# A change to a kernel

A Trainium2 kernel in Tile for eight cores. Each change is traced through the code before it is run; then its result is given, and at the end why.

## The inputs

From the reference program:

~~~python
D_MODEL = 2048
BATCH = 1
SEQ = 256
DEPTH = 1
GRID_W = 64
N_DIFF_HEADS = 8
DIFF_QK_DIM = 64
DIFF_V_DIM = 2 * DIFF_QK_DIM
DIFF_QK_COLS = N_DIFF_HEADS * 2 * DIFF_QK_DIM
DIFF_WIDTH = N_DIFF_HEADS * DIFF_V_DIM
Q_BLOCK = 128
N_NA_HEADS = 8
NA_HEAD_DIM = 128
NA_WIDTH = N_NA_HEADS * NA_HEAD_DIM
NA_KR_MAX = 8
NA_KC = 16
NA_SPAN = 2 * NA_KC
IN_COLS = 2 * DIFF_QK_COLS + DIFF_WIDTH + 3 * NA_WIDTH + 2 * D_MODEL
D_FF = 5632
CONV_W = 3
LN_EPS = 1e-5
RMS_EPS = 1e-5
DEEPNORM_ALPHA = (2.0 * DEPTH) ** 0.25
DEEPNORM_BETA = (8.0 * DEPTH) ** -0.25
kernel_name = "hybrid_diffattn_natten_convffn_deepnorm"
_drawn_inputs = setup_float32
def setup_float32(seed: int = 0) -> dict:
    key = jax.random.key(0)
    ks = jax.random.split(key, 21)
    f32 = jnp.float32
    n = lambda k, shape, s: jax.random.normal(k, shape, f32) * s
    L = DEPTH
    return {
        "x": jax.random.normal(ks[0], (BATCH, SEQ, D_MODEL), f32),
        "w_in": n(ks[1], (L, D_MODEL, IN_COLS), D_MODEL ** -0.5),
        "b_in": n(ks[2], (L, IN_COLS), 0.02),
        "lam_q1": n(ks[3], (L, DIFF_QK_DIM), 0.1),
        "lam_k1": n(ks[4], (L, DIFF_QK_DIM), 0.1),
        "lam_q2": n(ks[5], (L, DIFF_QK_DIM), 0.1),
        "lam_k2": n(ks[6], (L, DIFF_QK_DIM), 0.1),
        "subln_g": 1.0 + n(ks[7], (L, DIFF_V_DIM), 0.02),
        "rpb": n(ks[8], (L, N_NA_HEADS, 2 * NA_KR_MAX - 1, 2 * NA_KC - 1), 0.02),
        "w_branch_a": n(ks[9], (L, DIFF_WIDTH, D_MODEL), DIFF_WIDTH ** -0.5),
        "w_branch_b": n(ks[10], (L, NA_WIDTH, D_MODEL), NA_WIDTH ** -0.5),
        "w_out": n(ks[11], (L, D_MODEL, D_MODEL), DEEPNORM_BETA * D_MODEL ** -0.5),
        "ln1_g": 1.0 + n(ks[12], (L, D_MODEL), 0.02),
        "ln1_b": n(ks[13], (L, D_MODEL), 0.02),
        "w_up": n(ks[14], (L, D_MODEL, 2 * D_FF), D_MODEL ** -0.5),
        "conv_w": n(ks[15], (L, CONV_W, 2 * D_FF), CONV_W ** -0.5),
        "conv_b": n(ks[16], (L, 2 * D_FF), 0.02),
        "w_down": n(ks[17], (L, D_FF, D_MODEL), DEEPNORM_BETA * D_FF ** -0.5),
        "ln2_g": 1.0 + n(ks[18], (L, D_MODEL), 0.02),
        "ln2_b": n(ks[19], (L, D_MODEL), 0.02),
    }
def setup_float32(seed=0):
    import zlib
    import numpy as np
    out = dict(_drawn_inputs(seed))
    spreads = {}
    factors = {'lam_q1': 8.0,
     'lam_k1': 6.632,
     'lam_q2': 34.297,
     'lam_k2': 3.084,
     'subln_g': 8.0,
     'rpb': 64.0,
     'ln1_g': 2.77,
     'conv_b': 6.401,
     'ln2_g': 8.067,
     'ln2_b': 8.287,
     'ln1_b': 6.197}
    for name, (base, spread) in spreads.items():
        noise = np.random.default_rng([zlib.crc32(name.encode()), seed]).standard_normal(out[name].shape)
        drawn = base * np.exp(spread * noise) if base else spread * noise
        out[name] = __import__('jax').numpy.asarray(drawn.astype(out[name].dtype))
    for name, factor in factors.items():
        out[name] = (out[name] * factor).astype(out[name].dtype)
    return out
def setup_inputs():
    return {k: jnp.asarray(v).astype(jnp.bfloat16) for k, v in setup_float32(0).items()}
~~~

## The kernel

This version passes the check below.

~~~python
import contextlib
import math
import ml_dtypes
import numpy as np
import concourse.bass as bass
import concourse.tile as tile
from concourse import mybir
F32 = mybir.dt.float32
BF16 = mybir.dt.bfloat16
ACT = mybir.ActivationFunctionType
ALU = mybir.AluOpType
AX = mybir.AxisListType
ALL = ("core_a", "core_b", "hbm")
ALPHA = 2.0 ** 0.25
LAMBDA_INIT = 0.8 - 0.6 * math.exp(0.0)
EPS = 1e-5
SEGS = ((0, 128), (128, 128))
DEPTH = 3
ENGINES = {
    mybir.EngineType.PE,
    mybir.EngineType.DVE,
    mybir.EngineType.Activation,
    mybir.EngineType.Pool,
    mybir.EngineType.SP,
}
GROUPS = [list(range(8))]
def input_shard_spec():
    return {
        "x": (None, None, ALL),
        "ln1_g": (None, ALL),
        "ln1_b": (None, ALL),
        "w_branch_a": (None, None, ALL),
        "w_branch_b": (None, None, ALL),
        "w_out": (None, None, ALL),
        "w_down": (None, None, ALL),
        "ln2_g": (None, ALL),
        "ln2_b": (None, ALL),
    }
P_SLOPE, P_QSCALE, P_LAM, P_RMS, P_GAIN, P_GAIN1 = 0, 2, 4, 5, 6, 7
def _consts():
    p = np.arange(128)
    ident = np.eye(128)
    q = np.arange(256).reshape(2, 128)
    k = np.arange(256)
    alib = -np.abs(q[:, :, None] - k[None, None, :]).transpose(1, 0, 2).reshape(128, 512)
    c = p % 64
    kc = k % 64
    start = np.clip(c - 8, 0, 48)
    valid = (kc[None, :] >= start[:, None]) & (kc[None, :] < start[:, None] + 16)
    mask = np.where(valid, 0.0, -1e30)
    flip = np.zeros((128, 128))
    for rr in range(2):
        for j in range(64):
            flip[rr * 64 + j, rr * 64 + 63 - j] = 1.0
    tables = np.stack(
        [np.concatenate([alib, 0 * flip], axis=1), np.concatenate([mask, mask, flip], axis=1)]
    )
    par = np.zeros((8, 128, 8))
    for r in range(8):
        kind, i = r % 2, r // 2
        if kind == 0:
            par[r, :, P_SLOPE] = 2.0 ** -(2 * i + 1)
            par[r, :, P_SLOPE + 1] = 2.0 ** -(2 * i + 2)
            par[r, 0:64, P_QSCALE] = 0.125
            par[r, 64:128, P_QSCALE + 1] = 0.125
            par[r, :, P_LAM] = 1.0
            par[r, :, P_RMS] = -0.5
            par[r, :, P_GAIN] = 1.0 - LAMBDA_INIT
        else:
            par[r, :, P_SLOPE : P_SLOPE + 2] = 1.0
            par[r, :, P_QSCALE] = 128.0 ** -0.5
            par[r, :, P_GAIN1] = 1.0
    return ident, tables, par
def kernel(tc: tile.TileContext, ins: dict, outs: list) -> None:
    with tc.manual_schedule(engines=ENGINES):
        _kernel(tc, ins, outs)
def _kernel(tc, ins, outs):
    nc = tc.nc
    out = outs[0]
    PE, V, S, P = nc.tensor, nc.vector, nc.scalar, nc.gpsimd
    def flat(name, offset, ap):
        t = ins[name]
        base = t[tuple(slice(None) for _ in t.shape)]
        return bass.AP(base.tensor, base.offset + offset, ap)
    ident_np, tables_np, par_np = _consts()
    ident_d = nc.inline_tensor(ident_np.astype(ml_dtypes.bfloat16), name="c_ident")
    tables_d = nc.inline_tensor(tables_np.astype(ml_dtypes.bfloat16), name="c_tables")
    par_d = nc.inline_tensor(par_np.astype(np.float32), name="c_par")
    with (
        tc.sbuf_pool(name="sb", bufs=1) as sb,
        tc.psum_pool(name="pp", bufs=8) as pp,
    ):
        early_cm = tc.sbuf_pool(name="early", bufs=1)
        early = early_cm.__enter__()
        def ps(shape, dtype=F32):
            return pp.tile(shape, dtype, tag="ps", name="ps")
        def mm(o, w, r, start, stop):
            PE.matmul(o, w, r, start=start, stop=stop, skip_group_check=True)
        xT = sb.tile([128, 16, 256], BF16, name="xT")
        oh_all = [sb.tile([128, 8, 256], BF16, name=f"oh_all{h}") for h in range(2)]
        y_all = [sb.tile([128, 8, 2, 128], BF16, name=f"y_all{s}") for s in range(2)]
        u_all = sb.tile([128, 2, 8, 2, 129], BF16, name="u_all")
        st_all = sb.tile([8, 2, 256], F32, name="st_all")
        g_all = sb.tile([128, 5, 8, 256], BF16, name="g_all")
        gt_all = sb.tile([128, 4, 256], BF16, name="gt_all")
        s2_all = [sb.tile([128, 8, 6], F32, name=f"s2_all{s}") for s in range(2)]
        o_all = [sb.tile([128, 8, 256], BF16, name=f"o_all{s}") for s in range(2)]
        ident = sb.tile([128, 128], BF16, name="ident")
        xo = sb.tile([128, 2, 256], BF16, name="xo")
        wq = early.tile([128, 16, 256], BF16, name="wq")
        wk_ = early.tile([128, 16, 256], BF16, name="wk_")
        wv = early.tile([128, 16, 256], BF16, name="wv")
        wg = early.tile([128, 2, 16, 256], BF16, name="wg")
        cst = early.tile([128, 640], BF16, name="cst")
        stg = early.tile([8, 128], BF16, name="stg")
        sts = early.tile([5, 128], BF16, name="sts")
        stc = early.tile([128, 128], BF16, name="stc")
        vec = sb.tile([128, 8], F32, name="vec")
        lvec = sb.tile([128, 5], F32, name="lvec")
        cvec = sb.tile([128, 44], F32, name="cvec")
        wa = sb.tile([128, 8, 256], BF16, name="wa")
        wb = sb.tile([128, 8, 256], BF16, name="wb")
        wo = sb.tile([128, 16, 256], BF16, name="wo")
        wu = sb.tile([128, 16, 1408], BF16, name="wu")
        par = sb.tile([128, 8], F32, name="par")
        bv = early.tile([1, 256], BF16, name="bv")
        lamv = early.tile([128, 4, 64], BF16, name="lamv")
        rel = early.tile([128, 2, 2, 256], BF16, name="rel")
        g2 = sb.tile([128, 256], BF16, name="g2")
        b2 = sb.tile([128, 256], BF16, name="b2")
        def mat(name):
            return ins[name][0]
        queue = []
        def load(dst, src, depth=None, after=None):
            i = nc.sync.dma_start(out=dst, in_=src)
            waits = [] if after is None else [after]
            if depth is not None and len(queue) >= depth:
                waits.append(queue[-depth])
            for w in waits:
                tc.add_manual_dep(
                    i.ins, w.ins.name,
                    mybir.DependencyInfo(mybir.DependencyClass.Sync, mybir.DependencyReason.DATA),
                    reason="loads give way to exchanges",
                )
            queue.append(i)
        ones = sb.tile([128, 128], BF16, name="ones")
        onesm = sb.tile([8, 128], F32, name="onesm")
        epst = sb.tile([128, 1], F32, name="epst")
        onet = sb.tile([128, 1], F32, name="onet")
        wmt = early.tile([128, 512], BF16, name="wmt")
        xot = sb.tile([128, 2, 256], BF16, name="xot")
        def body(cc, stack):
            sems = list(cc.sems)
            def bcast(dst, src, pat, **how):
                s = sems.pop(0)
                n = cc.remote_dma_broadcast_einops(dst, src, remote_sem=s, repeat=pat, **how)
                cc.wait_inc(s, n, acquire=[dst])
            nc.sync.dma_start(out=xo[:], in_=ins["x"][0].rearrange("(t p) c -> p t c", p=128))
            S.dma_start(out=ident[:], in_=ident_d[:, :])
            pid = nc.partition_id()
            kind, pair = pid & 1, pid >> 1
            col0 = kind * 3072 + pair * 256
            S.preload_act_table_set("natural_log_exp_and_others")
            P.memset(stc[:], 0.0)
            V.memset(ones[:], 1.0)
            V.memset(onesm[:], 1.0 / 2048.0)
            V.memset(epst[:], EPS)
            V.memset(onet[:], 1.0)
            V.memset(wmt[:], 0.0)
            bi = ins["b_in"]
            w2 = mat("w_in").rearrange("(k p) c -> p k c", p=128)
            def load_qkv(dst, g, ks, after=None):
                for k in ks:
                    load(dst[:, k : k + 4, :], w2[:, k : k + 4, bass.ds(col0 + g * 1024, 256)], after=after)
            def load_gate(g):
                for k in range(0, 16, 4):
                    load(wg[:, g, k : k + 4, :], w2[:, k : k + 4, bass.ds(pid * 256 + 6144 + 2048 * g, 256)])
            load_qkv(wq, 0, (0, 4))
            for g in range(2):
                S.dma_start(
                    out=stg[2 * g : 2 * g + 2, :],
                    in_=bi[0, bass.ds(col0 + g * 1024, 256)].rearrange("(m c) -> m c", c=128),
                )
            for g in range(2):
                S.dma_start(
                    out=stg[4 + 2 * g : 6 + 2 * g, :],
                    in_=bi[0, bass.ds(pid * 256 + 6144 + 2048 * g, 256)].rearrange("(m c) -> m c", c=128),
                )
            S.dma_start(out=par[:], in_=par_d[bass.ds(pid, 1), :, :].rearrange("o p f -> p (o f)"))
            warm = ps([128, 512])
            px = ps([128, 2, 256], BF16)
            for m in range(2):
                for t in range(2):
                    PE.transpose(px[:, m, t * 128 : (t + 1) * 128], xo[:, t, m * 128 : (m + 1) * 128], ident[:])
            V.tensor_copy(xot[:, 0, :], px[:, 0, :])
            xcopy = S.copy(xot[:, 1, :], px[:, 1, :])
            for _ in range(10):
                mm(warm[:], ident[:], wmt[:], True, True)
            for m in range(2):
                bcast(xT[:, m::2, :], xot[:, m, :], "R p t -> S p R t")
            for i, n in enumerate(("lam_q1", "lam_k1", "lam_q2", "lam_k2")):
                P.dma_start(out=lamv[:, i, :], in_=flat(n, 0, [[0, 128], [1, 64]]))
            for h in range(2):
                for t in range(2):
                    for rr in range(2):
                        (P if h == 0 else S).dma_start(
                            out=rel[rr * 64 : (rr + 1) * 64, h, t, :].rearrange("p (r c) -> p r c", r=4),
                            in_=flat(
                                "rpb", pair * 930 + (h * 465 + (7 - 2 * t - rr) * 31 - 48), [[1, 64], [31, 4], [1, 64]]
                            ),
                        )
            P.dma_start(out=sts[0:1, :], in_=ins["subln_g"][0:1, :])
            for j, n in enumerate(("ln1_g", "ln1_b")):
                P.dma_start(out=sts[1 + 2 * j : 3 + 2 * j, :], in_=ins[n][0, :].rearrange("(m c) -> m c", c=128))
            P.dma_start(out=bv[:], in_=bi[0:1, bass.ds(col0 + 2048, 256)])
            for t in range(4):
                src = ins["conv_w"][0, t, :] if t < 3 else ins["conv_b"][0, :]
                src = src.rearrange("(g c) -> g c", c=5632)
                for g in range(2):
                    P.dma_start(
                        out=stc[11 * t + 5 * g : 11 * t + 5 * g + 5, :],
                        in_=src[g, bass.ds(pid * 704, 640)].rearrange("(i c) -> i c", c=128),
                    )
                    P.dma_start(
                        out=stc[11 * t + 10 : 11 * t + 11, 64 * g : 64 * g + 64],
                        in_=src[g : g + 1, bass.ds(pid * 704 + 640, 64)],
                    )
            P.dma_start(out=g2[:], in_=flat("ln2_g", 0, [[0, 128], [1, 256]]))
            P.dma_start(out=b2[:], in_=flat("ln2_b", 0, [[0, 128], [1, 256]]))
            load_qkv(wq, 0, (8, 12), after=xcopy)
            load_qkv(wk_, 1, range(0, 16, 4))
            load(cst[:], tables_d[bass.ds(kind, 1), :, :].rearrange("o p f -> p (o f)"))
            load_qkv(wv, 2, range(0, 16, 4))
            load_gate(0)
            load_gate(1)
            def load_to(dst, n, kk, after=None):
                src = mat(n).rearrange("(k p) c -> p k c", p=128)
                for k in range(0, kk, 4):
                    load(dst[:, k : k + 4], src[:, k : k + 4], DEPTH, after)
            load_to(wa, "w_branch_a", 8)
            load_to(wb, "w_branch_b", 8)
            wup = mat("w_up").rearrange("(k p) (g c) -> p k g c", p=128, c=5632)
            up_parts = {
                "g0": (0, 0, 256, 0, 4), "v0": (1, 0, 256, 768, 4), "vt": (1, 640, 64, 704, 8),
                "g1": (0, 256, 448, 256, 2), "v1": (1, 256, 384, 1024, 2),
            }
            chunks = [(part, k) for part in up_parts for k in range(0, 16, up_parts[part][4])]
            def load_up(n, after, depth=DEPTH):
                for _ in range(min(n, len(chunks))):
                    part, k = chunks.pop(0)
                    g, c0, c1, d0, kk = up_parts[part]
                    load(
                        wu[:, k : k + kk, d0 : d0 + c1], wup[:, k : k + kk, g, bass.ds(pid * 704 + c0, c1)], depth, after
                    )
            tmp_cm = tc.sbuf_pool(name="tmp", bufs=1, reuse_waits="tile")
            tmp = tmp_cm.__enter__()
            def v1(r):
                return vec[:, r : r + 1]
            def qk_mm(pq, w, order):
                for k in order:
                    for h in range(2):
                        mm(pq[:, h, :], w[:, k, h * 128 : (h + 1) * 128], xT[:, k, :], k == 0 and h == 0, k == 15)
            pq = ps([128, 2, 256])
            qk_mm(pq, wq, (0, 2, 4, 6, 1, 3, 5, 7, *range(8, 16)))
            pvec = ps([128, 8], BF16)
            PE.transpose(pvec[:], stg[:], ident[0:8, 0:8])
            V.tensor_copy(vec[:], pvec[:])
            qz = tmp.tile([128, 2, 2, 256], BF16, name="qz")
            bq1 = tmp.tile([128, 2], F32, name="bq1")
            V.tensor_scalar(bq1[:], vec[:, 0:2], par[:, P_QSCALE + 1 : P_QSCALE + 2], None, ALU.mult)
            for h in range(2):
                V.tensor_scalar(qz[:, h, 0, :], pq[:, h, :], v1(h), par[:, P_QSCALE : P_QSCALE + 1], ALU.add, ALU.mult)
            for h in range(2):
                S.activation(
                    qz[:, h, 1, :], pq[:, h, :], ACT.Identity, bias=bq1[:, h : h + 1],
                    scale=par[:, P_QSCALE + 1 : P_QSCALE + 2],
                )
            slid = tmp.tile([128, 2, 128], BF16, name="slid")
            for h in range(2):
                V.tensor_scalar(slid[:, h, :], ident[:], par[:, P_SLOPE + h : P_SLOPE + h + 1], None, ALU.mult)
            lprod = tmp.tile([128, 2, 64], F32, name="lprod")
            V.tensor_tensor(lprod[:], lamv[:, 0::2, :], lamv[:, 1::2, :], ALU.mult)
            ldot = tmp.tile([128, 2], F32, name="ldot")
            V.tensor_reduce(ldot[:], lprod[:], AX.X, ALU.add)
            lexp = tmp.tile([128, 2], F32, name="lexp")
            S.activation(lexp[:], ldot[:], ACT.Exp)
            nlam = tmp.tile([128, 1], F32, name="nlam")
            V.tensor_scalar(nlam[:], lexp[:, 1:2], lexp[:, 0:1], -LAMBDA_INIT, ALU.subtract, ALU.add)
            V.tensor_tensor(nlam[:], nlam[:], par[:, P_LAM : P_LAM + 1], ALU.mult)
            pk = ps([128, 2, 256])
            qk_mm(pk, wk_, range(16))
            kk_ = [tmp.tile([128, 256], BF16, name=f"kk{h}") for h in range(2)]
            S.activation(kk_[0][:], pk[:, 0, :], ACT.Identity, bias=v1(2))
            V.tensor_scalar(kk_[1][:], pk[:, 1, :], v1(3), None, ALU.add)
            am = [tmp.tile([128, 2, 256], BF16, name=f"am{h}") for h in range(2)]
            held = []
            def normalise(h, t, sm, pe):
                rc = tmp.tile([128, 2], F32, name="rc", bufs=2)
                V.reciprocal(rc[:], sm[:])
                V.tensor_scalar(pe[:, 1, :], pe[:, 1, :], rc[:, 1:2], nlam[:], ALU.mult, ALU.mult)
                V.scalar_tensor_tensor(am[h][:, t, :], pe[:, 0, :], rc[:, 0:1], pe[:, 1, :], ALU.mult, ALU.add)
            for h in range(2):
                for t in range(2):
                    sc = ps([128, 2, 256])
                    mm(
                        sc[:], slid[:, h, :],
                        cst[:, t * 256 : (t + 1) * 256].unsqueeze(1).broadcast_to((128, 2, 256)), True, False,
                    )
                    mm(sc[:, 0, :], cst[:, 512:640], rel[:, h, t, :], False, False)
                    for j in range(2):
                        mm(sc[:, j, :], qz[:, h, j, t * 128 : (t + 1) * 128], kk_[h][:], False, True)
                    nm = tmp.tile([128, 2], F32, name="nm", bufs=4)
                    V.tensor_reduce(nm[:], sc[:], AX.X, ALU.max, negate=True)
                    sm = tmp.tile([128, 2], F32, name="sm", bufs=4)
                    pe = tmp.tile([128, 2, 256], F32, tag="pe", name="pe", bufs=4)
                    for j in range(2):
                        S.activation(
                            pe[:, j, :], sc[:, j, :], ACT.Exp, bias=nm[:, j : j + 1], accum_out=sm[:, j : j + 1]
                        )
                    held.append((h, t, sm, pe))
            for args in held:
                normalise(*args)
            vt = [tmp.tile([128, 256], BF16, name=f"vt{t}") for t in range(2)]
            def value_mm(t):
                pv = ps([128, 256])
                for k in range(16):
                    mm(pv[:], xT[:, k, t * 128 : (t + 1) * 128], wv[:, k, :], k == 0, False)
                mm(pv[:], ones[0:1, :], bv[:], False, True)
                S.copy(vt[t][:], pv[:])
            value_mm(0)
            pg = {}
            sig = [sb.tile([128, 4, 128], F32, name=f"sig{s}") for s in range(2)]
            def gate_mm(g, s, k0, k1):
                if k0 == 0:
                    pg[g, s] = ps([128, 2, 128])
                for k in range(k0, k1):
                    for m in range(2):
                        mm(
                            pg[g, s][:, m, :], wg[:, g, k, m * 128 : (m + 1) * 128],
                            xT[:, k, s * 128 : (s + 1) * 128], k == 0 and m == 0, k == 15,
                        )
            def sigmoid(g, s):
                zt = tmp.tile([128, 2, 128], F32, name="zt", bufs=2)
                for m in range(2):
                    V.tensor_scalar(zt[:, m, :], pg[g, s][:, m, :], v1(4 + 2 * g + m), -80.0, ALU.add, ALU.max)
                d = sig[s][:, 2 * g : 2 * g + 2, :]
                S.activation(d, zt[:], ACT.Exp, scale=-1.0)
                S.activation(d, d, ACT.Ln, bias=onet[:])
                S.activation(d, d, ACT.Exp, scale=-1.0)
            po = [None, None]
            osq = tmp.tile([128, 2, 256], BF16, name="osq")
            orl = tmp.tile([128, 2, 256], F32, name="orl")
            oh = sb.tile([128, 2, 256], BF16, name="oh")
            def turn(h):
                pt = ps([128, 2, 256], BF16)
                for kt in range(2):
                    for t in range(2):
                        PE.transpose(
                            pt[:, kt, t * 128 : (t + 1) * 128], am[h][:, t, kt * 128 : (kt + 1) * 128], ident[:]
                        )
                aT = tmp.tile([128, 2, 256], BF16, name=f"aT{h}")
                V.tensor_copy(aT[:], pt[:])
                return aT
            def weigh(h, aT):
                po[h] = ps([128, 256])
                for kt in range(2):
                    mm(po[h][:], vt[kt][:, h * 128 : (h + 1) * 128], aT[:, kt, :], kt == 0, kt == 1)
                S.activation(osq[:, h, :], po[h][:], ACT.Square)
            def rms(h):
                pss = ps([128, 256])
                mm(pss[:], ones[:], osq[:, h, :], True, True)
                S.activation(orl[:, h, :], pss[:], ACT.Ln, bias=epst[:], scale=1.0 / 128.0)
                S.activation(orl[:, h, :], orl[:, h, :], ACT.Exp, scale=par[:, P_RMS : P_RMS + 1])
                i = V.scalar_tensor_tensor(oh[:, h, :], po[h][:], sgl[:], orl[:, h, :], ALU.mult, ALU.mult)
                bcast(oh_all[h][:], oh[:, h, :], "R p f -> S p R f")
                return i
            aT0 = turn(0)
            value_mm(1)
            aT1 = turn(1)
            weigh(0, aT0)
            gate_mm(0, 0, 0, 4)
            weigh(1, aT1)
            pl = ps([128, 5], BF16)
            PE.transpose(pl[:], sts[:], ident[0:5, 0:5])
            V.tensor_copy(lvec[:], pl[:])
            sgl = sb.tile([128, 1], F32, name="sgl")
            V.tensor_scalar(sgl[:], lvec[:, 0:1], par[:, P_GAIN : P_GAIN + 1], par[:, P_GAIN1 : P_GAIN1 + 1], ALU.mult, ALU.add)
            gate_mm(0, 0, 4, 8)
            rms(0)
            gate_mm(0, 0, 8, 16)
            mark = rms(1)
            load_to(wo, "w_out", 16, mark)
            load_up(1, mark)
            gate_mm(1, 0, 0, 16)
            sigmoid(0, 0)
            gate_mm(0, 1, 0, 16)
            sigmoid(1, 0)
            sigmoid(0, 1)
            pxm = ps([128, 256])
            for k in range(2):
                mm(pxm[:], ones[:], xT[:, k, :], k == 0, k == 1)
            xa = sb.tile([128, 2, 256], F32, name="xa")
            pab = [ps([128, 2, 2, 128]) for _ in range(2)]
            def branch_mm(s, h):
                for m in range(2):
                    for j in range(2):
                        w = (wa, wb)[j]
                        for i in range(4):
                            mm(
                                pab[s][:, m, j, :], w[:, 2 * i + h, m * 128 : (m + 1) * 128],
                                oh_all[h][:, 2 * i + j, s * 128 : (s + 1) * 128],
                                (h, j, m, i) == (0, 0, 0, 0), h == 1 and i == 3,
                            )
            def branch_out(s):
                ysend = sb.tile([128, 2, 128], BF16, name=f"ysend{s}")
                yt = tmp.tile([128, 2, 2, 128], F32, tag="pe", name="yt", bufs=4)
                sg = sig[s][:].rearrange("p (j m) f -> p m j f", m=2)
                for m in range(2):
                    V.tensor_tensor(yt[:, m], pab[s][:, m], sg[:, m], ALU.mult)
                    i = V.tensor_tensor(ysend[:, m], yt[:, m, 0], yt[:, m, 1], ALU.add)
                bcast(y_all[s][:], ysend[:], "R p m f -> S p R m f")
                return i
            branch_mm(0, 0)
            branch_mm(0, 1)
            load_up(3, branch_out(0))
            for m in range(2):
                V.scalar_tensor_tensor(xa[:, m, :], pxm[:], -1.0 / 256.0, xot[:, m, :], ALU.mult, ALU.add)
            gate_mm(1, 1, 0, 16)
            sigmoid(1, 1)
            branch_mm(1, 0)
            branch_mm(1, 1)
            load_up(1, branch_out(1))
            pcv = ps([128, 128], BF16)
            PE.transpose(pcv[:], stc[:], ident[:])
            V.tensor_copy(cvec[:], pcv[:, 0:44])
            tmp_cm.__exit__(None, None, None)
            early_cm.__exit__(None, None, None)
            late = stack.enter_context(tc.sbuf_pool(name="late", bufs=1, reuse_waits="tile"))
            wk = stack.enter_context(tc.sbuf_pool(name="wk", bufs=2, reuse_waits="tile"))
            wd = late.tile([128, 8, 5, 256], BF16, name="wd")
            wdt = late.tile([128, 4, 256], BF16, name="wdt")
            u = late.tile([128, 2, 256], F32, name="u")
            stsend = sb.tile([1, 2, 256], F32, name="stsend")
            uqs = []
            for s, (t0, n) in enumerate(SEGS):
                usend = late.tile([128, 2, 129], BF16, name=f"usend{s}")
                uq = late.tile([128, 2, 2, n], BF16, name=f"uq{s}")
                V.tensor_copy(usend[:, :, 128:129], lvec[:, 1 + 2 * s : 3 + 2 * s].unsqueeze(2))
                ph = ps([128, 2, 128])
                for m in range(2):
                    for k in range(16):
                        mm(ph[:, m, :], wo[:, k, m * 128 : (m + 1) * 128], y_all[s][:, k // 2, k % 2, :], k == 0, k == 15)
                us = u[:, :, t0 : t0 + n]
                V.scalar_tensor_tensor(us, xa[:, :, t0 : t0 + n], ALPHA, ph[:], ALU.mult, ALU.add)
                V.tensor_scalar(usend[:, 0, 0:n], u[:, 0, t0 : t0 + n], lvec[:, 1:2], None, ALU.mult)
                mark = S.activation(usend[:, 1, 0:n], u[:, 1, t0 : t0 + n], ACT.Copy, scale=lvec[:, 2:3])
                bcast(u_all[:, s], usend[:], "R p m f -> S p R m f")
                if s == 0:
                    load_up(2, mark)
                V.tensor_copy(uq[:, 0], us)
                S.activation(uq[:, 1], us, ACT.Square)
                uqs.append(uq)
            def stats(s):
                pst = ps([1, 2, 128])
                for m in range(2):
                    mm(pst[:], ones[:, 0:1], uqs[s][:, :, m, :], m == 0, m == 1)
                return V.tensor_copy(stsend[:, :, s * 128 : s * 128 + 128], pst[:])
            stats(0)
            def load_down():
                for i in (0, 1, 5, 2, 3, 4):
                    if i == 5:
                        for q in range(4):
                            load(
                                wdt[:, q, :],
                                flat("w_down", (640 + 16 * q) * 256, [[704 * 256, 8], [256, 16], [1, 256]]), 6,
                            )
                        continue
                    for r in (0, 4):
                        load(
                            wd[:, r : r + 4, i, :],
                            flat("w_down", (r * 704 + i * 128) * 256, [[256, 128], [704 * 256, 4], [1, 256]]), 6,
                        )
            def wcol(m):
                return 640 if m == 10 else m * 128 if m < 5 else 128 + m * 128
            def up_mm(pu, m, s):
                c = wcol(m)
                for k in range(16):
                    rhs = u_all[:, :, k // 2, k % 2, :] if s is None else u_all[:, s, k // 2, k % 2, :]
                    o = pu[:] if s is None else pu[:, s, :]
                    mm(o, wu[:, k, c : c + 128], rhs, k == 0, k == 15)
            order = [0, 5, 1, 6, 10, 2, 7, 3, 8, 4, 9]
            NF = 3
            pus = [ps([128, 2, 129]) for _ in range(NF)]
            for i in range(NF):
                up_mm(pus[i], order[i], 0)
                if i == 0:
                    mark = stats(1)
                    load_up(99, mark, 5)
                    load_down()
                    bcast(st_all[:], stsend[:], "R p j f -> S (R p) j f")
            up_mm(pus[0], order[0], 1)
            pmv = ps([128, 2, 256])
            mm(pmv[:], onesm[:], st_all[:], True, True)
            nmean = late.tile([128, 256], F32, name="nmean")
            V.tensor_scalar(nmean[:], pmv[:, 0, :], -1.0, None, ALU.mult)
            msq = late.tile([128, 256], F32, name="msq")
            S.activation(msq[:], pmv[:, 0, :], ACT.Square)
            rstd = late.tile([128, 256], F32, name="rstd")
            V.tensor_tensor(rstd[:], pmv[:, 1, :], msq[:], ALU.subtract)
            S.activation(rstd[:], rstd[:], ACT.Ln, bias=epst[:])
            S.activation(rstd[:], rstd[:], ACT.Exp, scale=-0.5)
            ag = late.tile([128, 4], F32, name="ag")
            P.tensor_scalar(ag[:], lvec[:, 1:5], ALPHA, None, ALU.mult)
            cs = late.tile([128, 11], F32, name="cs")
            P.tensor_tensor(cs[:], cvec[:, 0:11], cvec[:, 11:22], ALU.add)
            P.tensor_tensor(cs[:], cs[:], cvec[:, 22:33], ALU.add)
            r2 = rstd[:].rearrange("p (s t) -> p s t", s=2)
            nm2 = nmean[:].rearrange("p (s t) -> p s t", s=2)
            glu, todo = {}, []
            x1t = late.tile([128, 2, 256], F32, name="x1t")
            x1a = late.tile([128, 2, 256], BF16, name="x1a")
            def folded(m, pu):
                c12 = wk.tile([128, 2], F32, name="c12", bufs=3)
                S.copy(c12[:], pu[:, :, 128])
                cbx = wk.tile([128, 1], F32, name="cbx", bufs=3)
                S.activation(
                    cbx[:], c12[:, 1:2], ACT.Identity, bias=cvec[:, 33 + m : 34 + m], scale=cs[:, m : m + 1]
                )
                hb = wk.tile([128, 258], F32, name="hb", bufs=3)
                S.mul(hb[:, 0:258:257], c12[:, 1:2].broadcast_to((128, 2)), -1.0)
                return m, pu, c12, cbx, hb
            def shifted(m, pu, c12, cbx, hb):
                hin = hb[:, 1:257]
                V.scalar_tensor_tensor(
                    hin.rearrange("p (s t) -> p s t", s=2), nm2, c12[:, 0:1], pu[:, :, 0:128], ALU.mult, ALU.add
                )
                P.tensor_tensor(hin, hin, rstd[:], ALU.mult)
                cx = wk.tile([128, 256], F32, name="cx")
                S.activation(cx[:], hin, ACT.Identity, bias=cbx[:], scale=cvec[:, 11 + m : 12 + m])
                return m, hb, cx
            def gated(m, hb, cx):
                V.scalar_tensor_tensor(cx[:], hb[:, 0:256], cvec[:, m : m + 1], cx[:], ALU.mult, ALU.add)
                cv = wk.tile([128, 256], BF16, name="cv")
                V.scalar_tensor_tensor(cv[:], hb[:, 2:258], cvec[:, 22 + m : 23 + m], cx[:], ALU.mult, ALU.add)
                if m == 10:
                    gl = wk.tile([64, 256], BF16, name="glt", bufs=1)
                    S.activation(gl[:], cv[0:64, :], ACT.Gelu)
                    vv = wk.tile([64, 256], BF16, name="vvt", bufs=1)
                    V.tensor_copy(vv[:], cv[64:128, :])
                    def tail():
                        gts = late.tile([64, 256], BF16, name="gts")
                        V.tensor_tensor(gts[:], gl[:], vv[:], ALU.mult)
                        bcast(gt_all[:], gts[:], "R (q a) f -> S (R a) q f", sizes={"a": 16})
                    todo.append(tail)
                elif m < 5:
                    gl = wk.tile([128, 256], BF16, name="gl", bufs=4)
                    S.activation(gl[:], cv[:], ACT.Gelu)
                    glu[m] = gl
                else:
                    i = m - 5
                    gs = late.tile([128, 256], BF16, name=f"gs{i}")
                    V.tensor_tensor(gs[:], glu[i][:], cv[:], ALU.mult)
                    bcast(g_all[:, i], gs[:], "R p f -> S p R f")
            def step(idx, m):
                if idx < NF:
                    pu = pus[idx]
                    if idx > 0:
                        up_mm(pu, m, 1)
                else:
                    pu = ps([128, 2, 129])
                    up_mm(pu, m, None)
                return folded(m, pu)
            NT = len(order)
            fold, held = step(0, order[0]), None
            S.preload_act_table(ACT.Gelu)
            for idx in range(NT):
                cur = fold
                if idx + 1 < NT:
                    fold = step(idx + 1, order[idx + 1])
                nxt = shifted(*cur)
                while todo:
                    todo.pop(0)()
                if held is not None:
                    gated(*held)
                held = nxt
                if idx in (3, 4, 5, 6):
                    m = (idx - 3) // 2
                    if idx % 2:
                        P.tensor_tensor(x1t[:, m, :], u[:, m, :], nmean[:], ALU.add)
                    else:
                        P.tensor_tensor(x1t[:, m, :], x1t[:, m, :], rstd[:], ALU.mult)
                if idx == 8:
                    for m in range(2):
                        S.activation(
                            x1a[:, m, :], x1t[:, m, :], ACT.Identity, bias=ag[:, 2 + m : 3 + m], scale=ag[:, m : m + 1]
                        )
            gated(*held)
            S.preload_act_table_set("natural_log_exp_and_others")
            pd = [ps([128, 256]) for _ in range(2)]
            def down_mm(s, i):
                t0 = s * 128
                if i == 5:
                    for q in range(4):
                        mm(pd[s][:], gt_all[:, q, t0 : t0 + 128], wdt[:, q, :], False, False)
                else:
                    for r in range(8):
                        mm(pd[s][:], g_all[:, i, r, t0 : t0 + 128], wd[:, r, i, :], i == 0 and r == 0, i == 4 and r == 7)
            for i in (0, 1, 5):
                for s in range(2):
                    down_mm(s, i)
            for s in range(2):
                for m in range(2):
                    mm(pd[s][:, m * 128 : (m + 1) * 128], x1a[:, m, s * 128 : (s + 1) * 128], ident[:], False, False)
            gp, rs2, nmr, mv = [], [], [], []
            for s in range(2):
                for i in (2, 3, 4):
                    down_mm(s, i)
            def spread(s):
                s2 = late.tile([128, 6], F32, name=f"s2send{s}")
                V.bn_stats(s2[:], pd[s][:])
                bcast(s2_all[s][:], s2[:], "R p f -> S p R f")
                gpt = late.tile([128, 256], F32, name=f"gpt{s}")
                V.tensor_tensor(gpt[:], pd[s][:], g2[:], ALU.mult)
                return gpt
            def finish(s, gpt):
                mv = sb.tile([128, 2], F32, name=f"mv{s}")
                V.bn_aggr(mv[:], s2_all[s][:])
                rs = sb.tile([128, 1], F32, name=f"rs2{s}")
                S.activation(rs[:], mv[:, 1:2], ACT.Ln, bias=epst[:])
                S.activation(rs[:], rs[:], ACT.Exp, scale=-0.5)
                nb = sb.tile([128, 1], F32, name=f"nb{s}")
                V.tensor_scalar(nb[:], mv[:, 0:1], rs[:], -1.0, ALU.mult, ALU.mult)
                tt = wk.tile([128, 256], F32, name="tt")
                V.scalar_tensor_tensor(tt[:], g2[:], nb[:], b2[:], ALU.mult, ALU.add)
                osend = late.tile([128, 256], BF16, name=f"osend{s}")
                return osend, V.scalar_tensor_tensor(osend[:], gpt[:], rs[:], tt[:], ALU.mult, ALU.add)
            def store(s):
                return nc.sync.dma_start(
                    out=out[0, s * 128 : (s + 1) * 128, :], in_=o_all[s][:].rearrange("p r f -> p (r f)")
                )
            o0, _ = finish(0, spread(0))
            p1 = spread(1)
            bcast(o_all[0][:], o0[:], "R p f -> S p R f")
            o1, last = finish(1, p1)
            bcast(o_all[1][:], o1[:], "R p f -> S p R f")
            tc.add_manual_dep(
                store(0).ins, last.ins.name,
                mybir.DependencyInfo(mybir.DependencyClass.Sync, mybir.DependencyReason.DATA),
                reason="the last exchange goes first",
            )
            store(1)
        shared = [xT, *oh_all, *y_all, u_all, st_all, g_all, gt_all, *s2_all, *o_all]
        with (
            tc.collective(replica_groups=GROUPS, shared_outs=[t[:] for t in shared], sems=20) as cc,
            contextlib.ExitStack() as stack,
        ):
            body(cc, stack)
~~~

## The check

Each version is built for the chip and then run in the instruction-level simulator with its race detector on. The run must end, and the outputs must be finite and agree with the reference within bounds. A version can fail by a data race, a semaphore race, a deadlock, NaN or inf, wrong values, a read of memory that it has not written, or a refusal by the build. The simulator fills memory that was never written with NaN and refuses most reads of bytes that still belong to an earlier tile. Tile gives a tile its slot at its first write; tiles of one tag take their slots in the order in which the code first writes them, while other ready work may be reordered; a deadlock over slots is found when the kernel is built. The race detector takes semaphore waits and drains, with what follows from them, as order. Queue order serves between TensorE's matmuls and transposes, except in the row-tile case below; on another engine it does not order a compute instruction's write after an earlier compute instruction's read, whatever the distance. It also counts as data races, when nothing orders them, two engines on one PSUM bank and 32-partition quadrant, reads included; two matmuls from different row tiles of one tiling mode into one bank and quadrant; and two Pool instructions in which different Q7 cores both read or both write the same 16 partitions, the cores being counted from each operand's start partition. A wait on an engine's compute instruction covers its earlier compute instructions. Most reads of SBUF or PSUM bytes last written under another tensor's name are refused, padding included.

## Change 1, to the kernel above

~~~diff
--- before.py
+++ after.py
@@ -26,7 +26,6 @@
 GROUPS = [list(range(8))]
 def input_shard_spec():
     return {
-        "x": (None, None, ALL),
         "ln1_g": (None, ALL),
         "ln1_b": (None, ALL),
         "w_branch_a": (None, None, ALL),
@@ -106,7 +105,6 @@
         s2_all = [sb.tile([128, 8, 6], F32, name=f"s2_all{s}") for s in range(2)]
         o_all = [sb.tile([128, 8, 256], BF16, name=f"o_all{s}") for s in range(2)]
         ident = sb.tile([128, 128], BF16, name="ident")
-        xo = sb.tile([128, 2, 256], BF16, name="xo")
         wq = early.tile([128, 16, 256], BF16, name="wq")
         wk_ = early.tile([128, 16, 256], BF16, name="wk_")
         wv = early.tile([128, 16, 256], BF16, name="wv")
@@ -155,7 +153,12 @@
                 s = sems.pop(0)
                 n = cc.remote_dma_broadcast_einops(dst, src, remote_sem=s, repeat=pat, **how)
                 cc.wait_inc(s, n, acquire=[dst])
-            nc.sync.dma_start(out=xo[:], in_=ins["x"][0].rearrange("(t p) c -> p t c", p=128))
+            xf = wg[:, 0].rearrange("p k c -> p (k c)").rearrange("p (t c) -> p t c", t=2)
+            x2 = ins["x"][0].rearrange("(t p) c -> p t c", p=128)
+            def load_x(c):
+                nc.sync.dma_start(out=xf[:, :, c * 512 : (c + 1) * 512], in_=x2[:, :, c * 512 : (c + 1) * 512])
+            load_x(0)
+            load_x(1)
             S.dma_start(out=ident[:], in_=ident_d[:, :])
             pid = nc.partition_id()
             kind, pair = pid & 1, pid >> 1
@@ -175,7 +178,11 @@
             def load_gate(g):
                 for k in range(0, 16, 4):
                     load(wg[:, g, k : k + 4, :], w2[:, k : k + 4, bass.ds(pid * 256 + 6144 + 2048 * g, 256)])
-            load_qkv(wq, 0, (0, 4))
+            load_qkv(wq, 0, (0,))
+            load_x(2)
+            load_qkv(wq, 0, (4,))
+            load_x(3)
+            load_qkv(wq, 0, (8, 12))
             for g in range(2):
                 S.dma_start(
                     out=stg[2 * g : 2 * g + 2, :],
@@ -188,16 +195,18 @@
                 )
             S.dma_start(out=par[:], in_=par_d[bass.ds(pid, 1), :, :].rearrange("o p f -> p (o f)"))
             warm = ps([128, 512])
-            px = ps([128, 2, 256], BF16)
-            for m in range(2):
-                for t in range(2):
-                    PE.transpose(px[:, m, t * 128 : (t + 1) * 128], xo[:, t, m * 128 : (m + 1) * 128], ident[:])
-            V.tensor_copy(xot[:, 0, :], px[:, 0, :])
-            xcopy = S.copy(xot[:, 1, :], px[:, 1, :])
-            for _ in range(10):
+            for _ in range(4):
                 mm(warm[:], ident[:], wmt[:], True, True)
-            for m in range(2):
-                bcast(xT[:, m::2, :], xot[:, m, :], "R p t -> S p R t")
+            def turn_x(c):
+                for half in range(2):
+                    px = ps([128, 2, 256], BF16)
+                    k0 = 4 * c + 2 * half
+                    for k in range(2):
+                        for t in range(2):
+                            PE.transpose(
+                                px[:, k, t * 128 : (t + 1) * 128], xf[:, t, (k0 + k) * 128 : (k0 + k + 1) * 128], ident[:]
+                            )
+                    (V.tensor_copy, S.copy)[half](xT[:, k0 : k0 + 2, :], px[:])
             for i, n in enumerate(("lam_q1", "lam_k1", "lam_q2", "lam_k2")):
                 P.dma_start(out=lamv[:, i, :], in_=flat(n, 0, [[0, 128], [1, 64]]))
             for h in range(2):
@@ -227,18 +236,13 @@
                     )
             P.dma_start(out=g2[:], in_=flat("ln2_g", 0, [[0, 128], [1, 256]]))
             P.dma_start(out=b2[:], in_=flat("ln2_b", 0, [[0, 128], [1, 256]]))
-            load_qkv(wq, 0, (8, 12), after=xcopy)
             load_qkv(wk_, 1, range(0, 16, 4))
             load(cst[:], tables_d[bass.ds(kind, 1), :, :].rearrange("o p f -> p (o f)"))
             load_qkv(wv, 2, range(0, 16, 4))
-            load_gate(0)
-            load_gate(1)
-            def load_to(dst, n, kk, after=None):
+            def load_to(dst, n, ks, after=None):
                 src = mat(n).rearrange("(k p) c -> p k c", p=128)
-                for k in range(0, kk, 4):
+                for k in ks:
                     load(dst[:, k : k + 4], src[:, k : k + 4], DEPTH, after)
-            load_to(wa, "w_branch_a", 8)
-            load_to(wb, "w_branch_b", 8)
             wup = mat("w_up").rearrange("(k p) (g c) -> p k g c", p=128, c=5632)
             up_parts = {
                 "g0": (0, 0, 256, 0, 4), "v0": (1, 0, 256, 768, 4), "vt": (1, 640, 64, 704, 8),
@@ -261,7 +265,18 @@
                     for h in range(2):
                         mm(pq[:, h, :], w[:, k, h * 128 : (h + 1) * 128], xT[:, k, :], k == 0 and h == 0, k == 15)
             pq = ps([128, 2, 256])
-            qk_mm(pq, wq, (0, 2, 4, 6, 1, 3, 5, 7, *range(8, 16)))
+            turn_x(0)
+            turn_x(1)
+            for c in range(4):
+                qk_mm(pq, wq, range(4 * c, 4 * c + 4))
+                if c < 2:
+                    turn_x(c + 2)
+            load_gate(0)
+            load_gate(1)
+            nc.sync.dma_start(out=xot[:], in_=xT[:, bass.ds(pid * 2, 2), :])
+            load_to(wa, "w_branch_a", (0, 4))
+            load_to(wb, "w_branch_b", (0, 4))
+            load_to(wo, "w_out", (0,))
             pvec = ps([128, 8], BF16)
             PE.transpose(pvec[:], stg[:], ident[0:8, 0:8])
             V.tensor_copy(vec[:], pvec[:])
@@ -366,36 +381,40 @@
                 for kt in range(2):
                     mm(po[h][:], vt[kt][:, h * 128 : (h + 1) * 128], aT[:, kt, :], kt == 0, kt == 1)
                 S.activation(osq[:, h, :], po[h][:], ACT.Square)
-            def rms(h):
-                pss = ps([128, 256])
-                mm(pss[:], ones[:], osq[:, h, :], True, True)
-                S.activation(orl[:, h, :], pss[:], ACT.Ln, bias=epst[:], scale=1.0 / 128.0)
-                S.activation(orl[:, h, :], orl[:, h, :], ACT.Exp, scale=par[:, P_RMS : P_RMS + 1])
-                i = V.scalar_tensor_tensor(oh[:, h, :], po[h][:], sgl[:], orl[:, h, :], ALU.mult, ALU.mult)
-                bcast(oh_all[h][:], oh[:, h, :], "R p f -> S p R f")
+            def rms_mm(h):
+                mm(pss[:, h, :], ones[:], osq[:, h, :], True, True)
+            def rms():
+                S.activation(orl[:], pss[:], ACT.Ln, bias=epst[:], scale=1.0 / 128.0)
+                S.activation(orl[:], orl[:], ACT.Exp, scale=par[:, P_RMS : P_RMS + 1])
+                for h in range(2):
+                    i = V.scalar_tensor_tensor(oh[:, h, :], po[h][:], sgl[:], orl[:, h, :], ALU.mult, ALU.mult)
+                    bcast(oh_all[h][:], oh[:, h, :], "R p f -> S p R f")
                 return i
             aT0 = turn(0)
             value_mm(1)
             aT1 = turn(1)
             weigh(0, aT0)
-            gate_mm(0, 0, 0, 4)
+            gate_mm(0, 0, 0, 2)
             weigh(1, aT1)
             pl = ps([128, 5], BF16)
             PE.transpose(pl[:], sts[:], ident[0:5, 0:5])
             V.tensor_copy(lvec[:], pl[:])
             sgl = sb.tile([128, 1], F32, name="sgl")
             V.tensor_scalar(sgl[:], lvec[:, 0:1], par[:, P_GAIN : P_GAIN + 1], par[:, P_GAIN1 : P_GAIN1 + 1], ALU.mult, ALU.add)
-            gate_mm(0, 0, 4, 8)
-            rms(0)
-            gate_mm(0, 0, 8, 16)
-            mark = rms(1)
-            load_to(wo, "w_out", 16, mark)
-            load_up(1, mark)
+            pss = ps([128, 2, 256])
+            rms_mm(0)
+            gate_mm(0, 0, 2, 6)
+            rms_mm(1)
+            mark = rms()
+            load_to(wo, "w_out", (4, 8, 12), mark)
+            load_up(3, mark)
+            gate_mm(0, 0, 6, 16)
             gate_mm(1, 0, 0, 16)
             sigmoid(0, 0)
             gate_mm(0, 1, 0, 16)
             sigmoid(1, 0)
             sigmoid(0, 1)
+            gate_mm(1, 1, 0, 10)
             pxm = ps([128, 256])
             for k in range(2):
                 mm(pxm[:], ones[:], xT[:, k, :], k == 0, k == 1)
@@ -425,7 +444,7 @@
             load_up(3, branch_out(0))
             for m in range(2):
                 V.scalar_tensor_tensor(xa[:, m, :], pxm[:], -1.0 / 256.0, xot[:, m, :], ALU.mult, ALU.add)
-            gate_mm(1, 1, 0, 16)
+            gate_mm(1, 1, 10, 16)
             sigmoid(1, 1)
             branch_mm(1, 0)
             branch_mm(1, 1)
@@ -488,7 +507,7 @@
                     rhs = u_all[:, :, k // 2, k % 2, :] if s is None else u_all[:, s, k // 2, k % 2, :]
                     o = pu[:] if s is None else pu[:, s, :]
                     mm(o, wu[:, k, c : c + 128], rhs, k == 0, k == 15)
-            order = [0, 5, 1, 6, 10, 2, 7, 3, 8, 4, 9]
+            order = [0, 1, 5, 6, 10, 2, 7, 3, 8, 4, 9]
             NF = 3
             pus = [ps([128, 2, 129]) for _ in range(NF)]
             for i in range(NF):
@@ -649,7 +668,7 @@
                 reason="the last exchange goes first",
             )
             store(1)
-        shared = [xT, *oh_all, *y_all, u_all, st_all, g_all, gt_all, *s2_all, *o_all]
+        shared = [*oh_all, *y_all, u_all, st_all, g_all, gt_all, *s2_all, *o_all]
         with (
             tc.collective(replica_groups=GROUPS, shared_outs=[t[:] for t in shared], sems=20) as cc,
             contextlib.ExitStack() as stack,
~~~

### Trace

1. The hunks, in order.
- `input_shard_spec` drops `"x"`, so `ins["x"]` is the whole [1, 256, 2048] input on each core.
- Tile `xo` (1024 bytes per partition) leaves pool `sb`.
- `xf`, a view of `wg[:, 0]`, and `load_x(c)` replace the load of `xo`. Two column chunks go first.
- The `wq` loads interleave with `load_x(2)` and `load_x(3)`, and all four `wq` pieces lose `after=xcopy`.
- `warm` gets 4 matmuls. `turn_x(c)` transposes into two `px` tiles of tag "ps" and copies to `xT`. Both `bcast` calls into `xT` go.
- `load_gate`, `wa` and `wb` move later. `load_to` takes a list `ks`.
- `pq` is built in four parts among the `turn_x` calls. A DMA fills `xot` from `xT` at `bass.ds(pid * 2, 2)`. `wo` rows 0–3 load early.
- `rms` splits into `rms_mm` and one `rms` with `pss` [128, 2, 256] F32. Gate splits move, and `load_up(1, mark)` becomes 3.
- `gate_mm(1, 1)` is split at k = 10. `order` swaps 5 and 1. `xT` leaves `shared`.

2. Shapes of `xf`. `wg[:, 0]` is [128, 16, 256], which is 4096 contiguous elements, split as t = 2 by 2048. `x2` is [128, 2, 2048]. For c = 0 both sides are [128, 2, 512] at columns 0–511; for c = 3 the columns are 1536–2047. Four chunks cover all of `xf`, each loaded before any transpose is written in the code. The bytes carry the name `wg` throughout, so no foreign-name read arises.

3. Values in `xT`. For c = 0, half = 0, k0 = 0; for c = 2, half = 1, k0 = 10; for c = 3, half = 1, k0 = 14. Each `px[:, k, t * 128 ...]` is the transpose of `xf[:, t, (k0 + k) * 128 ...]`, so `xT[p, k, t]` is x[t, 128k + p]. The old exchange put core R's half m at `xT[:, m::2]` row R, index 2R + m, channel 256R + 128m + p. The layouts agree. `px` is bf16, 1024 bytes, inside one bank, with even unit-step runs of 128; the Trainium skill's PSUM page says such transposes land at their own addresses. Reads of PSUM by VectorE and ScalarE with SBUF output are legal.

4. Does the gate load overwrite x too soon? The trace order is `turn_x(0)`, `turn_x(1)`, part 0 of `pq`, `turn_x(2)`, part 1, `turn_x(3)`, parts 2 and 3, then `load_gate(0)`. Every reader of `xf` is traced before `load(wg[:, g, k : k + 4, :], ...)`, and the writer is the same tile. Tile's tracked write-after-read dependency makes the sync queue wait on the PE transposes. No overlap remains.

5. Can that wait close a cycle? Before `load_gate` on sync stand the four `load_x`, four `wq` pieces, four `wk_`, `cst` and four `wv`. `turn_x(3)` stands on PE behind parts 0 and 1, which need `wq` rows 0–7 and `xT` rows 0–7. The `wq` rows, and the x chunks that `turn_x` transposes and copies into `xT`, are loaded earlier on sync, and `ident` comes from ScalarE's queue. No wait points to a later instruction.

6. Accumulation of `pq`. `start` is true only at k = 0, h = 0. The h = 1 first matmul meets cleared bits and overwrites. Parts c = 1..3 have `start` false, and `stop` comes at k = 15. The transposes between them do clear the bits of a bank, so the question is whether a `px` shares pq's bank. Two live tiles have separate banks, and `pq` is live from its first write until `qz` is made. The accumulation survives.

7. PSUM slots by first write: `warm` 0, `px` 1–4, `pq` 5, `px` 6–9, `pvec` 10, `pk` 11, `sc` 12–15, `pv` 16, `pt` 17, `pv` 18, `pt` 19, `po[0]` 20, `pg00` 21, `po[1]` 22, `pl` 23, `pss` 24, `pg10` 25, `pg01` 26, `pg11` 27, `pxm` 28, `pab0` 29, `pab1` 30. Number 8 needs `warm` done; number 13 needs `pq`, freed by the `qz` lines, which precede it. Number 28 needs `po[0]`, last read in `rms()`; 29 needs `pg00`, freed in `sigmoid(0, 0)`; 35 needs `pg11`, freed in `sigmoid(1, 1)` before `branch_out(1)`. Each release is traced earlier, even for strict rotation.

8. The dynamic `xot` load. Source offset is pid * 512 elements along the row, at most index 14 with length 2, inside 16. Partition is dim 0, so the skill's SBUF rule holds; both sides are [128, 2, 256] bf16. pid registers already serve sync DMAs in `load_qkv`. Who wrote these bytes? V wrote halves 0 and S halves 1, all traced before. For core 7 the rows 14–15 are S's from `turn_x(3)`. The order depends on Tile treating the register slice as possibly any row of `xT`. The tracker's treatment of such an SBUF slice is not printed; tracking the dependency is its stated job. Rows 2pid + m hold channels 256 pid + 128 m + p, which equals the old `xot`. `xa` reads `xot` much later and gets its wait from the DMA's semaphore.

9. Merged `rms`. `pss` is 2 × 256 × 4 = 2048 bytes, one bank. `rms_mm(1)` has start true and clears bits, not data, so columns 0–255 keep head 0. Nothing reads between the two matmuls; ScalarE's Ln reads all 512 after both. `orl` is [128, 2, 256] F32, and the in-place Exp waits as tracked. `pss` and `sgl` are bound in `body` before `rms()` runs. `po[0]` and `po[1]` each stay live until their V read.

10. Gate splits: `gate_mm(0, 0)` covers 0–2, 2–6, 6–16; `gate_mm(1, 1)` covers 0–10, 10–16. k0 == 0 allocates once, and `sigmoid` follows the last part in each case. `pxm` and `pab[0]` lie in other banks while `pg[1, 1]` is open.

11. Loads. `wo` gets (0) then (4, 8, 12), all 16 rows; `wa` and `wb` get (0, 4). `chunks` has 4 + 4 + 2 + 8 + 8 = 26; consumption is 3, 3, 1, 2, then the rest. Nine pieces precede `load_up(99, mark, 5)`, whose mark follows the first `up_mm` on PE. That `up_mm` needs only the four `g0` pieces, which are among the nine. `xcopy` has no remaining use.

12. `order` now runs 0, 1, 5, 6, 10, 2, 7, 3, 8, 4, 9. `glu[0]` and `glu[1]` exist before m = 5 and 6 read them; 2, 3, 4 precede 7, 8, 9. The fifth `gl` takes the slot of `gl` 0, read at m = 5 already. `pus[1]` gets m = 1 in both segments through `order[i]` and `step`.

13. Exchanges. The remaining uses are oh 2, y 2, u 2, st 1, gt 1, g 5, s2 2, o 2, which is 17 of 20 semaphores; formerly 19, so leftovers existed already. Did the removed exchange order anything else? Each remaining `bcast` waits on its own semaphore with `acquire=[dst]`, and its destinations are `sb` tiles that only the exchanges write. Nothing depended on `xT` as a start barrier in the printed lines.

14. No fault follows from the code. The riskiest new access is the register-offset read of `xT` for `xot`; it closes on the copies in `turn_x(3)` being traced before it and on Tile's dependency tracking. The reuse of `wg` closes on `load_gate(0)` standing after the last transpose. The forecast is a pass.

Verdict before the run: it passes the check (chance of passing: 87 in 100).

### Result

The version passed the check.

## Why change 1 passed

A near version read memory that it had not written, or went out of bounds:

~~~text
concourse.bass_interp.WorkerFailure: Worker process crashed during simulation: 1 (exit code 1), 2 (exit code 1), 3 (exit code 1), 4 (exit code 1), 5 (exit code 1), 6 (exit code 1), 7 (exit code 1), 8 (exit code 1)
Worker 1 raised RuntimeError: Attempt to read data for sbuf tensor xT_105 (id: 6) accessed memory that's uninitialized
(The other workers' errors are in this exception's `raised`, and on stderr.)
~~~

From that version to this one:

~~~diff
--- before.py
+++ after.py
@@ -240,14 +240,8 @@
             load(cst[:], tables_d[bass.ds(kind, 1), :, :].rearrange("o p f -> p (o f)"))
             load_qkv(wv, 2, range(0, 16, 4))
-            load_gate(0)
-            load_gate(1)
-            nc.sync.dma_start(out=xot[:], in_=xT[:, bass.ds(pid * 2, 2), :])
             def load_to(dst, n, ks, after=None):
                 src = mat(n).rearrange("(k p) c -> p k c", p=128)
                 for k in ks:
                     load(dst[:, k : k + 4], src[:, k : k + 4], DEPTH, after)
-            load_to(wa, "w_branch_a", (0, 4))
-            load_to(wb, "w_branch_b", (0, 4))
-            load_to(wo, "w_out", (0,))
             wup = mat("w_up").rearrange("(k p) (g c) -> p k g c", p=128, c=5632)
             up_parts = {
@@ -278,4 +272,10 @@
                 if c < 2:
                     turn_x(c + 2)
+            load_gate(0)
+            load_gate(1)
+            nc.sync.dma_start(out=xot[:], in_=xT[:, bass.ds(pid * 2, 2), :])
+            load_to(wa, "w_branch_a", (0, 4))
+            load_to(wb, "w_branch_b", (0, 4))
+            load_to(wo, "w_out", (0,))
             pvec = ps([128, 8], BF16)
             PE.transpose(pvec[:], stg[:], ident[0:8, 0:8])
~~~

The place that could most easily have broken is the new read of `xT` by `nc.sync.dma_start(out=xot[:], in_=xT[:, bass.ds(pid * 2, 2), :])`. Nothing fills `xT` but the copies in `turn_x`, `(V.tensor_copy, S.copy)[half](xT[:, k0 : k0 + 2, :], px[:])`. Tile orders a read after the writes traced before it, so the DMA must be traced after them.

In this version it stands after the `for c in range(4)` loop, whose last copies come from `turn_x(3)`. In the near version the same line stood after `load_qkv(wv, 2, range(0, 16, 4))`, before `turn_x(0)`. There no write preceded it, so nothing made it wait. The message names that tensor: "sbuf tensor xT_105 ... accessed memory that's uninitialized", for worker 1; all eight workers crashed, and the errors of the other seven are not printed.

The same move carries `load_gate(0)`. Its `wg[:, 0]` holds x through `xf`; traced before the transposes, the gate weights would be what the transposes read, a write that follows the loads and precedes the readers. That would have given wrong values; the near run stopped on `xT` and does not show it (not run).

The rule, that a dependency follows the order of tracing, comes from the code and the message.

On a chip. No chip run of this version is shown, and a pass in the simulator leaves that open.

The trace in hindsight. The forecast was right. Step 8 decided it, with step 4 for `wg`: both rest on readers and writers being traced in the right order, and the near run confirms that this order matters for `xT`; for `wg` it shows nothing. Step 8's doubt about a register slice is settled for the simulator: the passing run shows the read waited for written data.

Step 11 holds in "consumption is 3, 3, 1, 2, then the rest. Nine pieces precede": `load_up(2, mark)` at s = 0 follows `load_up(3, branch_out(0))` and `load_up(1, branch_out(1))`, giving 3 + 3 + 1 + 2 = 9, so the count stands. Recounted, 26 chunks and 17 exchanges also stand. Step 1 is false in "all four `wq` pieces lose `after=xcopy`": only the pieces at k = 8 and 12 had it, since `load_qkv(wq, 0, (0, 4))` passed no `after`. Nothing later in the trace rests on that clause.

To carry over. When a local computation replaces an exchange that filled a buffer, check that each DMA reading it, and each load that reuses the staging bytes, is traced after the copies and transposes that it depends on.
